# A change to a kernel

A Trainium2 kernel in raw Bass. Each change is traced through the code before it is run; then its result is given, and at the end why.

## The inputs

From the reference program:

~~~python
D_MODEL = 1024
BATCH = 1
SEQ = 256
DEPTH = 2
MIX_WIDTH = D_MODEL
POOL_WIDTH = MIX_WIDTH // 2
POOL_WINDOWS = (2, 4, 8, 16)
POOL_GROUPS = len(POOL_WINDOWS)
POOL_GC = POOL_WIDTH // POOL_GROUPS
N_HEADS = 4
QK_NOPE = 128
QK_ROPE = 64
V_HEAD = 128
QK_HEAD = QK_NOPE + QK_ROPE
MLA_WIDTH = N_HEADS * V_HEAD
Q_LORA = 384
KV_LORA = 256
ROPE_THETA = 10000.0
SOFTMAX_SCALE = 1.0 / math.sqrt(QK_HEAD)
Q_BLOCK = 128
IN_COLS = POOL_WIDTH + Q_LORA + KV_LORA + QK_ROPE
D_FF = 2816
N_SUBLAYERS = 3
EPS = 1e-6
DEPTH_2 = 1
D_MIX = D_MODEL
D_SSM = D_MIX // 2
D_ATTN = D_MIX - D_SSM
SSM_GROUP = 16
N_SSM_GROUPS = D_SSM // SSM_GROUP
SSM_STATE = 64
DT_MIN = 1e-3
DT_MAX = 1e-1
HEAD_DIM = 64
N_HEADS_2 = D_ATTN // HEAD_DIM
MOBA_BLOCK = 256
MOBA_TOPK = 3
Q_CHUNK = 16
D_FF_2 = -(-8 * D_MODEL // (3 * 256)) * 256
RMS_EPS = 1e-6
_first_inputs = second_inputs
_narrow_inputs = second_inputs
_drawn_inputs = setup_inputs
def setup_inputs(seed=0):
    out = dict(first_inputs(seed))
    for name, value in second_inputs(seed + 1).items():
        if name != "x":
            out[name + "_2"] = value
    return out
def setup_inputs(seed=0):
    import zlib
    import numpy as np
    out = dict(_drawn_inputs(seed))
    spreads = {}
    factors = {'q_a_norm': 3.371, 'ssm_a_re_2': 2.887}
    for name, (base, spread) in spreads.items():
        noise = np.random.default_rng([zlib.crc32(name.encode()), seed]).standard_normal(out[name].shape)
        drawn = base * np.exp(spread * noise) if base else spread * noise
        out[name] = __import__('jax').numpy.asarray(drawn.astype(out[name].dtype))
    for name, factor in factors.items():
        out[name] = (out[name] * factor).astype(out[name].dtype)
    return out
~~~

## The kernel

This version passes the check below. Parts that the changes do not touch are left out, as marked.

~~~python
import math
from contextlib import ExitStack
import numpy as np
import concourse.bass as bass
from concourse import mybir
F32 = mybir.dt.float32
F32R = mybir.dt.float32r
I32 = mybir.dt.int32
ALU = mybir.AluOpType
ACT = mybir.ActivationFunctionType
AX = mybir.AxisListType
P = 128
D = 1024
S = 256
TT = S // P
KC = D // P
FF = 2816
FB = FF // P
DEPTH = 2
NFFN = 2 * DEPTH + 1
EPS = 1e-6
HEADS = 4
POOLG = 4
QCH, KVCH = 3, 2
# ... lines 25 to 42 left out
C_FREQ, C_SIGN, C_ARE, C_AIM, C_DT, C_ID = 0, 1, 2, 18, 34, 50
# ... lines 44 to 49 left out
L_ADA, L_NORM, L_PSC, L_QN, L_KVN, L_N = 0, 72, 96, 100, 103, 105
# ... lines 51 to 57 left out
def split_two_pi(parts, bits):
    rest, out = TWO_PI, []
    for n in range(parts):
        if n == parts - 1:
            out.append(float(np.float32(rest)))
        else:
            scale = 2.0 ** (bits - 1 - math.floor(math.log2(rest)))
# ... lines 65 to 67 left out
class Steps:
    def __init__(self, engine, sem):
        self.engine, self.sem, self.n = engine, sem, 0
    def did(self, instruction):
        instruction.then_inc(self.sem, 1)
        self.n += 1
    def settle(self):
        self.engine.wait_ge(self.sem, self.n)
    def then(self, instruction):
        self.did(instruction)
        self.settle()
def program(nc, x_in, positions, consts, cols, rows, ada, ffn_gu, ffn_dn, mix_w, mix2_w, out):
    ctx = ExitStack()
    with ctx:
        def sem(name):
            return ctx.enter_context(nc.semaphore(name))
        def bank(name):
            return ctx.enter_context(nc.psum_tensor(name, [P, 512], F32))
        def sb(stack, name, shape, dt=F32):
            return stack.enter_context(nc.sbuf_tensor(name, shape, dt))
        x = sb(ctx, "x", [P, KC, S])
        xn = sb(ctx, "xn", [P, TT, D])
        sq_x = xn[:, :, :].rearrange("p t d -> p (t d)").rearrange("p (c s) -> p c s", c=KC)
        x_tok = x[:, :, :].rearrange("p c s -> p (c s)").rearrange("p (t d) -> p t d", t=TT)
        hT = sb(ctx, "hT", [P, KC, S])
# ... lines 93 to 96 left out
        zero = sb(ctx, "zero", [P, 16], F32R)
# ... lines 98 to 109 left out
        ones = sb(ctx, "ones", [P, P])
        tiny = sb(ctx, "tiny", [P, 2])
# ... lines 112 to 116 left out
        rms = sb(ctx, "rms", [P, 2])
        rstd = sb(ctx, "rstd", [P, 2])
# ... lines 119 to 129 left out
        ident = cst[:, C_ID:C_ID + P]
# ... lines 131 to 147 left out
        ma = sb(ctx, "ma", [P, 2, S])
# ... lines 149 to 151 left out
        rmsT = sb(ctx, "rmsT", [P, S])
        rstdT = sb(ctx, "rstdT", [P, S])
# ... lines 154 to 219 left out
        gu_bank = [bank("gu_bank0"), bank("gu_bank1")]
        yb = [bank(f"y_bank{n}") for n in range(4)]
        tb = [bank("t_bank0"), bank("t_bank1")]
        zb = [*gu_bank, *tb]
        x_loaded, c_act_loaded, masks_loaded, pos_loaded, lc_loaded, c_loaded = (
            sem("x_loaded"), sem("c_act_loaded"), sem("masks_loaded"), sem("pos_loaded"), sem("lc_loaded"), sem("c_loaded"))
        pro_loaded = [sem(f"pro_loaded{n}") for n in range(PRO)]
        ada_loaded = [sem(f"ada_loaded{n}") for n in range(STAGES)]
        mod_step = sem("mod_step")
        c_act_ready, one_each_set, parts_ps, parts_out, cols_ps, cols_used, sum0_done = (
            sem("c_act_ready"), sem("one_each_set"), sem("parts_ps"), sem("parts_out"), sem("cols_ps"), sem("cols_used"), sem("sum0_done"))
        gu_loaded = [sem("gu_loaded0"), sem("gu_loaded1")]
        dn_loaded = [sem("dn_loaded0"), sem("dn_loaded1")]
        unit_loaded = [sem(f"unit_loaded{n}") for n in range(RING)]
        wg_loaded, rows_loaded, stored = sem("wg_loaded"), [sem("row_loaded0"), sem("row_loaded1")], sem("stored")
        dve_step, act_step, pool_step = sem("dve_step"), sem("act_step"), sem("pool_step")
        ones_set, c_ready, bbd_done = sem("ones_set"), sem("c_ready"), sem("bbd_done")
        prep_act, prep_args, prep_dve = sem("prep_act"), sem("prep_args"), sem("prep_dve")
        mod_done, gg_done = sem("mod_done"), sem("gg_done")
        x_ready, sq_done, part_done, ss_ps, rms_ready, t_ready = sem("x_ready"), sem("sq_done"), sem("part_done"), sem("ss_ps"), sem("rms_ready"), sem("t_ready")
        fsq_done, fpart_done, fss_ps, fms_ready, frms_ready, xf_ready, xf_ps, x_tok_copied = (
            sem("fsq_done"), sem("fpart_done"), sem("fss_ps"), sem("fms_ready"), sem("frms_ready"), sem("xf_ready"), sem("xf_ps"), sem("x_tok_copied"))
        x_tok_ready, tok_rooted, xn_ready, tr_ready, hT_ready = sem("x_tok_ready"), sem("tok_rooted"), sem("xn_ready"), sem("tr_ready"), sem("hT_ready")
        hT_hi_done, hT_lo_done = sem("hT_hi_done"), sem("hT_lo_done")
        gu_hi_done, gu_lo_done, dn_hi_done, dn_lo_done = sem("gu_hi_done"), sem("gu_lo_done"), sem("dn_hi_done"), sem("dn_lo_done")
        gu1_hi_half = sem("gu1_hi_half")
        gu_ps, silu_done, prod_done, act_hi_done, act_done, dn_used, y_ps = (
            sem("gu_ps"), sem("silu_done"), sem("prod_done"), sem("act_hi_done"), sem("act_done"), sem("dn_used"), sem("y_ps"))
        tile_ps, tile_out, wout_done, mix_done = sem("tile_ps"), sem("tile_out"), sem("wout_done"), sem("mix_done")
        w_hi_done, w_lo_done = sem("w_hi_done"), sem("w_lo_done")
        sq_ready, lat_ss, lat_rooted, lat_done = sem("sq_ready"), sem("lat_ss"), sem("lat_rooted"), sem("lat_done")
        kr_turned, kr_ps, kr_ready, qr_ready, diff_ready = sem("kr_turned"), sem("kr_ps"), sem("kr_ready"), sem("qr_ready"), sem("diff_ready")
        sc_ps, sm_done, negm_ready, p_ready, pn_ready = sem("sc_ps"), sem("sm_done"), sem("negm_ready"), sem("p_ready"), sem("pn_ready")
        lift_ready, win_ps, win_out, near_zero, near_ps, near_out, near_done, u_out = (
            sem("lift_ready"), sem("win_ps"), sem("win_out"), sem("near_zero"), sem("near_ps"), sem("near_out"), sem("near_done"), sem("u_out"))
        bu_ps, bu_used, states_done, c_ps, v_used = sem("bu_ps"), sem("bu_used"), sem("states_done"), sem("c_ps"), sem("v_used")
        gelu_done, glu_ps, sig_done, glu_done, sq2_done, ssm_ss, ssm_rooted, mix2_done = (
            sem("gelu_done"), sem("glu_ps"), sem("sig_done"), sem("glu_done"), sem("sq2_done"), sem("ssm_ss"), sem("ssm_rooted"), sem("mix2_done"))
        sc2_ps, sm2_done, negm2_done, p2_done, pt_ps, pt_out, o_ps, o_done, o_rooted, on_done, ot_ps, kz_zero = (
# ... lines 259 to 264 stand in the diff
        def tok(t):
            return slice(P * t, P * (t + 1))
        def half_block(h):
            return slice(KC * P * h, KC * P * (h + 1))
        def mod_slot(q):
            if STAGES <= q < PRO:
# ... lines 271 to 284 left out
        def split_used(l, m):
            if m < SPLITS - KC:
                q = ZT + 8
                return tile_ps, TILES * l + [*range(1, ZT + 1), ZT + 3, ZT + 6, q, q + HEADS, q + HEADS + POOLG + TT][m]
# ... lines 289 to 302 left out
        def y_part(dc, mixer):
            if mixer or dc < 4:
                return yb[dc // 2][:, S * (dc % 2):S * (dc % 2 + 1)]
            return (*yb[2:], *tb)[dc - 4][:, 0:S]
        def ss_bank(kt):
            return (tb[1] if kt % 3 == 2 else gu_bank[0])[:, 0:S]
        def bank_full(dc, mixer):
            return dc - dc % 2 + 2 if mixer or dc < 4 else dc + 1
# ... lines 311 to 316 stand in the diff
        NORMS = 3 * DEPTH
        HT_TOK = KC * (NORMS + 1)
        Y_TOK = KC * NORMS
        @block.sync
        def _(sp_):
# ... lines 322 to 336 left out
            def units(src, at, which, used):
                for n in which:
                    if n >= RING:
                        sp_.wait_ge(*used(n - RING))
                    sp_.dma_start(ring[:, n % RING, :], src[at + n])\
# ... lines 342 to 363 left out
            sp_.dma_start(c_row[:, :], rows[0:1].to_broadcast([P, D])).then_inc(c_loaded, 16)
            sp_.dma_start(cst[:, :], consts[:, :]).then_inc(masks_loaded, 16)
            sp_.wait_ge(ss_ps, 1)
            sp_.dma_start(pos_i, positions.to_broadcast([P, S])).then_inc(pos_loaded, 16)
# ... lines 368 to 392 left out
            for n, to in enumerate((row_b, gate_b)):
                sp_.dma_start(to[:, :], rows[n + 1:n + 2].to_broadcast([P, D])).then_inc(rows_loaded[n], 16)
            ffn_loads(4 * FB)
            for t in range(TT):
                for b in range(2):
                    sp_.wait_ge(x_tok_ready, 2 * TT + 2 * t + b + 1)
                    sp_.dma_start(out.rearrange("(t p) d -> p t d", p=P)[:, t, half(b)], x_tok[:, t, half(b)]).then_inc(stored, 16)
            sp_.wait_ge(stored, 16 * 2 * TT)
        @block.gpsimd
        def _(pool):
            step = Steps(pool, pool_step)
            pool.memset(ones[:, :], 1.0).then_inc(ones_set, 1)
            pool.memset(tiny[:, 0:1], EPS).then_inc(ones_set, 1)
            pool.memset(zero[:, :].bitcast(F32), 0.0).then_inc(ones_set, 1)
            pool.memset(tiny[:, 1:2], EPS * EPS).then_inc(ones_set, 1)
# ... lines 408 to 421 left out
            t1 = ma[:, 0, :].rearrange("p (s h) -> p s h", h=16)
            t2 = ma[:, 1, :].rearrange("p (s h) -> p s h", h=16)
            wide = [P, ST, 16]
            for r, (fr, fi, op) in enumerate(((bre, bim, ALU.subtract), (bim, bre, ALU.add))):
                step.did(pool.tensor_tensor(t1, fr, cre[:, :].unsqueeze(2).to_broadcast(wide), ALU.mult))
                step.then(pool.tensor_tensor(t2, fi, cim[:, :].unsqueeze(2).to_broadcast(wide), ALU.mult))
# ... lines 428 to 430 left out
            for n, (src, sign) in enumerate(((c_re, 1.0), (c_im, -1.0))):
                for g in range(2):
                    rows_ = slice(64 * g, 64 * g + 64)
                    step.then(pool.tensor_scalar(cz[rows_, n, :, g, :], src[rows_], sign, None, ALU.mult))
# ... lines 435 to 437 left out
            pool.wait_ge(tile_ps, TILES * DEPTH + 3)
            pool.memset(near[:, :, :, :], 0.0).then_inc(near_zero, 1)
            pool.wait_ge(near_zero, 1)
            for h in range(HEADS2):
                pool.memset(kz[64 * (1 - h % 2):64 * (2 - h % 2), h, :], 0.0).then_inc(kz_zero, 1)
# ... lines 443 to 461 stand in the diff
            def clear(bank_):
                pe.matmul(bank_[:, :], zero[:, 0:1].to_broadcast([P, P]), zero[:, 0:1].to_broadcast([P, 512]), start=True, stop=False)
            def busy(count):
                for _ in range(count):
                    pe.matmul(gu_bank[1][:, 0:S], ones[:, :], cst[:, C_ID:C_ID + S], start=True, stop=True)
            def transposes():
                for t in range(TT):
                    for c in range(KC):
                        if c % 4 == 0:
                            pe.wait_ge(xn_ready, 2 * t + c // 4 + 1)
                        last = pe.transpose(yb[c // 2][:, S * (c % 2) + P * t:S * (c % 2) + P * (t + 1)], xn[:, t, tok(c)], ident)
                        if t == TT - 1 and c % 2:
# ... lines 474 to 481 left out
            def product(to, w):
                for c in range(KC):
                    last = passes(to, [a[:, tok(c)] for a in w], (hT_hi[:, c, :], hT_lo[:, c, :]), c == 0, c == KC - 1)
# ... lines 485 to 509 left out
            def by_chunk(kt, targets, chunks=range(KC)):
                for c in chunks:
                    pe.wait_ge(hT_hi_done, KC * kt + c + 1)
                    if c < KC - 1:
# ... lines 514 to 517 left out
                        pe.wait_ge(hT_lo_done, KC * kt + c + 1)
                        for to, w, _, _, _ in targets:
                            pe.matmul(to, w(c)[0], hT_lo[:, c, :], start=False, stop=False)
                    else:
                        pe.wait_ge(hT_lo_done, KC * kt + c + 1)
                        for to, w, _, final, signal in targets:
                            last = passes(to, w(c), (hT_hi[:, c, :], hT_lo[:, c, :]), False, final)
                            if signal is not None:
                                last.then_inc(signal, 1)
# ... lines 527 to 529 left out
            def ffn(f, pair):
# ... lines 531 to 584 left out
                kt = 3 * (f // 2) + 2 * (f % 2)
# ... lines 586 to 611 left out
            def mixer(l):
# ... lines 613 to 647 left out
                pe.matmul(yb[2][:, 0:S], fold, rot[:, 0, 0, :], start=True, stop=True).then_inc(kr_ps, 1)
# ... lines 649 to 657 left out
                for g, sums in enumerate((sumA[:, 0], sumB[:, 0], sumA[:, 2], sumB[:, 2])):
                    to = tile_bank()
                    pe.matmul(to[:, 0:S], ring[:, POOL_UNIT % RING, tok(g)], sums[:, PADT:PADT + S], start=True, stop=True).then_inc(tile_ps, 1)
# ... lines 661 to 700 left out
                def head_out(h, turned_at):
# ... lines 702 to 704 left out
                    pe.matmul(to[:, P:S], v[:, 1, tok(h)], pT[:, h, S:S + P], start=False, stop=True).then_inc(tile_ps, 1)
# ... lines 706 to 746 left out
            pe.wait_ge(rms_ready, 1)
            clear(gu_bank[0])
# ... lines 749 to 755 left out
            first_products(KC - 3)
            parts(KC - 1)
            part_columns(KC - 1)
            first_products(KC - 2)
            first_products(KC - 1)
            for l in range(DEPTH):
# ... lines 762 to 780 stand in the diff
            busy(3)
            sums_of_both()
            base = TILES * DEPTH
            def input_weights(which):
                for n, u in enumerate(which):
                    for r in range(2):
                        for k in range(LIFT):
                            last = pe.transpose(yb[2 * n + r][:, tok(k)], bbk[:, r, k, 4 * u:4 * u + 4, :].rearrange("p s c -> p (s c)"), ident)
                        last.then_inc(win_ps, 1)
            pe.wait_ge(lift_ready, 1)
# ... lines 791 to 802 stand in the diff
                pe.wait_ge(tile_out, base + 3)
                for u in range(UT):
                    for r in range(2):
                        for s in range(4):
                            last = pe.matmul(tb[0][group(s), P * u:P * (u + 1)], bbk[:, r, 0, 4 * u + s, :], czk[:, r, 0:LIFT, 4 * u + s, :],
                                             start=r == 0, stop=r == 1)
                last.then_inc(near_ps, 1)
            def value_unit(m):
                pe.wait_ge(tile_out, base + 12)
                w = split_unit(DEPTH, 12 + m)
                for c in (2 * m, 2 * m + 1):
                    for t in range(TT):
                        last = passes(zb[t][:, :], (hT_hi[:, c, tok(t)], hT_lo[:, c, tok(t)]), [a[:, half(c % 2)] for a in w], c == 0, c == KC - 1)
# ... lines 816 to 819 left out
            def inputs():
                pe.wait_ge(win_out, 2 * UT)
                pe.wait_ge(u_out, UT)
                for u in range(UT):
                    for r in range(2):
                        for j in range(LIFT):
                            for s in range(4):
                                last = pe.matmul(yb[s][:, P * u + MT * r:P * u + MT * (r + 1)], win[group(s), r, u, LIFT - 1 - j, :],
# ... lines 828 to 847 left out
            def scores(h):
# ... lines 849 to 854 left out
                pe.matmul(to[:, 0:P], q2[:, h // 2, tok(0)], kz[:, h, 0:P], start=True, stop=False)
                pe.matmul(to[:, 0:P], ident, tri, start=False, stop=True)
                pe.matmul(to[:, P:P + S], q2[:, h // 2, tok(1)], kz[:, h, :], start=True, stop=False)
                pe.matmul(to[:, S:S + P], ident, tri, start=False, stop=True).then_inc(sc2_ps, 1)
            def turn2(h):
                pe.wait_ge(p2_done, 2 * h + 2)
                for c in range(3):
                    last = pe.transpose(head_bank(h)[:, tok(c)], pm2[:, h % 4, tok(c)], ident)
                last.then_inc(pt_ps, 1)
            def head_out2(h):
                pe.wait_ge(pt_out, h + 1)
                pe.wait_ge(tile_out, base + 14)
                cols_ = slice(HD2 * h, HD2 * (h + 1))
                pe.matmul(zb[0][:, cols_], pT2[:, h % 4, 0:P], v2[:, 0, cols_], start=True, stop=True)
                pe.matmul(zb[1][:, cols_], pT2[:, h % 4, P:S], v2[:, 0, cols_], start=True, stop=False)
# ... lines 870 to 875 stand in the diff
            pe.wait_ge(win_out, 2 * UT)
            for c in range(KC):
                pe.wait_ge(xf_ready, c + 1)
                for t in range(TT):
                    last = pe.transpose(yb[2 * t + c // 4][:, tok(c % 4)], x[:, c, tok(t)], ident)
# ... lines 881 to 910 left out
            def pair(stage, p):
                stage(2 * p)
                stage(2 * p + 1)
            def w_half(i, t):
                w = split_unit(DEPTH, 16 + i)
                pe.wait_ge(mix2_done, i // 2 + 1)
                for b in range(2):
                    last = passes(mix_bank[2 * t + b][:, :], (hT_hi[:, i, tok(t)], hT_lo[:, i, tok(t)]), [a[:, half(b)] for a in w], i == 0, i == KC - 1)
                    if i == KC - 1:
                        last.then_inc(y_ps, 1)
                if t == TT - 1 and i < KC - 1:
                    last.then_inc(wout_done, 1)
            def heads_onto_partitions():
                for t in range(TT):
                    pe.wait_ge(on_done, t + 1)
                    for c in range(4):
                        last = pe.transpose(yb[c // 2][:, S * (c % 2) + P * t:S * (c % 2) + P * (t + 1)], xn[:, t, 512 + P * c:512 + P * (c + 1)], ident)
                        if t == TT - 1 and c % 2:
                            last.then_inc(ot_ps, 1)
            for e in range(UT):
                glu(e)
            value_unit(3)
            ssm_sums()
            pair(scores, 0)
# ... lines 935 to 949 stand in the diff
                w_half(i, 1)
            heads_onto_partitions()
            for i in (3, 4):
                for t in range(TT):
                    w_half(i, t)
            for t in range(TT):
                for i in (5, 6, 7):
                    w_half(i, t)
            busy(6)
# ... lines 959 to 961 left out
        def _(act):
            step = Steps(act, act_step)
            eps = tiny[:, 0:1]
            def table(func):
                step.then(act.activation(junk[:, :], eps, func))
            def squares(kt):
                for c in range(KC):
                    if kt:
                        act.wait_ge(x_ready, KC * (kt - 1) + c + 1)
                    else:
                        act.wait_ge(x_loaded, 16)
                    act.activation(sq_x[:, c, :], x[:, c, :], ACT.Square).then_inc(sq_done, 1)
                    if kt == NORMS:
# ... lines 975 to 981 stand in the diff
                    act.wait_ge(t_ready, KC * kt + c + 1)
                    act.activation(hT_hi[:, c, :], hT[:, c, :], ACT.Identity, bias=mods[:, KC + c:KC + c + 1]).then_inc(hT_hi_done, 1)
            def tok_norm(t):
                a, b = ss[:, 2 * t:2 * t + 1], ss[:, 2 * t + 1:2 * t + 2]
                act.wait_ge(x_tok_ready, 2 * t + 1)
                step.then(act.activation(xn[:, t, half(0)], x_tok[:, t, half(0)], ACT.Square, accum_out=a))
                step.did(act.activation(a, a, ACT.Identity, bias=eps, scale=1.0 / D))
                act.wait_ge(x_tok_ready, 2 * t + 2)
                step.then(act.activation(xn[:, t, half(1)], x_tok[:, t, half(1)], ACT.Square, accum_out=b))
                act.activation(rms[:, t:t + 1], b, ACT.Sqrt, bias=a, scale=1.0 / D).then_inc(tok_rooted, 1)
            def tok_scaled(gain):
                def hi(n):
                    act.activation(hT_hi[:, ht_step(n), :], hT[:, ht_step(n), :], ACT.Copy).then_inc(hT_hi_done, 1)
                for j in (0, 2):
                    act.wait_ge(tr_ready, j + 1)
                    written = []
                    for c in (2 * j, 2 * j + 1):
                        step.did(act.activation(hT[:, c, :], yb[j][:, S * (c % 2):S * (c % 2 + 1)], ACT.Copy, scale=gain[:, c:c + 1]))
# ... lines 1000 to 1016 left out
            def split2(m):
                split_unit(DEPTH, m, m, split_used2(m - (2 * SLOTS if m > 21 else SLOTS)) if m >= 5 and m not in (19, 20) else None)
# ... lines 1019 to 1021 left out
            def split_block1(f):
                act.wait_ge(gu_loaded[1], 8 * FB * f + 16)
                for h, signal in enumerate((gu1_hi_half, gu_hi_done)):
                    act.activation(gu_hi[:, 1, h, :, :].rearrange("p c n -> p (c n)"), raw_gu[:, 1, half_block(h)], ACT.Copy).then_inc(signal, 1)
            def ffn(f, before_last=None, beside=lambda n: None):
# ... lines 1027 to 1037 left out
                def silu(n):
# ... lines 1039 to 1042 left out
                    act.activation(sg[:, b, :], gu_bank[b][:, 0:S], ACT.Silu).then_inc(silu_done, 1)
# ... lines 1044 to 1057 left out
            def mixer(l):
# ... lines 1059 to 1065 left out
                def softmax(h):
# ... lines 1067 to 1074 left out
                for n in range(ZT):
# ... lines 1076 to 1085 left out
                    if n in (3, 5):
                        a, chunks = ((0, QCH), (1, KVCH))[n // 5]
                        act.wait_ge(lat_ss, 2 * l + a + 1)
                        act.activation(lat_rms[:, a, :], yb[a][:, 0:S], ACT.Sqrt, bias=eps, scale=1.0 / (P * chunks)).then_inc(lat_rooted, 1)
# ... lines 1090 to 1123 left out
            def parts_to_rows(c):
# ... lines 1125 to 1127 left out
                act.activation(mod_parts[:, c % 2, :], yb[c % 2][:, 0:S], ACT.Copy).then_inc(parts_out, 1)
            def first_shifted(c):
                act.wait_ge(t_ready, c + 1)
                act.activation(hT_hi[:, c, :], hT[:, c, :], ACT.Identity, bias=mods[:, KC + c:KC + c + 1]).then_inc(hT_hi_done, 1)
# ... lines 1132 to 1162 left out
            for l in range(DEPTH):
# ... lines 1164 to 1170 left out
                root(3 * l + 1)
# ... lines 1172 to 1174 left out
                root(3 * l + 2)
# ... lines 1176 to 1179 left out
                else:
                    ffn(2 * l + 1)
                    split2(0)
                    split2(1)
                    act.wait_ge(dn_used, (FB - 1) * (2 * l + 1) + FB - 2)
                    split2(2)
                    act.wait_ge(lc_loaded, 16 * DEPTH + 16)
                table(ACT.Sqrt)
                squares(3 * l + 3)
                if l < DEPTH - 1:
                    root(3 * l + 3)
                    shifted(3 * l + 3)
            def input_weights(n):
                act.wait_ge(win_ps, n + 1)
                act.activation(win[:, n % 2, n // 2, :, :].rearrange("p k n -> p (k n)"), yb[n % 4][:, :], ACT.Copy).then_inc(win_out, 1)
# ... lines 1195 to 1201 stand in the diff
            for c in range(KC):
                act.wait_ge(t_ready, KC * NORMS + c + 1)
                act.activation(hT_hi[:, c, :], hT[:, c, :], ACT.Copy).then_inc(hT_hi_done, 1)
            split2(3)
            def tokens_out(n):
                act.wait_ge(xf_ps, 1)
                act.activation(x_tok[:, n // 2, half(n % 2)], yb[n][:, :], ACT.Copy).then_inc(x_tok_copied, 1)
            def by_place(a):
                return a.rearrange("p (m j) -> p j m", j=LIFT)
            def gelu(u):
                act.wait_ge(c_ps, u + 1)
                act.activation(by_place(y2[:, u, :]), tb[u % 2][:, 0:S].rearrange("p (j m) -> p j m", j=LIFT), ACT.Gelu_apprx_tanh).then_inc(gelu_done, 1)
            base = TILES * DEPTH
            split2(4)
            for n in range(12):
# ... lines 1217 to 1219 left out
                src = zb[n if n < 4 else n % 2]
                if n < 4:
                    act.activation(u2[:, n, :].rearrange("p (j m) -> p j m", j=LIFT), by_place(src[:, 0:S]), ACT.Copy).then_inc(u_out, 1)
                    act.wait_ge(u_out, n + 1)
                    act.sem_inc(tile_out, 1)
                elif n < 8:
                    act.activation(q2[:, n % 4, :], src[:, 0:S], ACT.Copy).then_inc(tile_out, 1)
# ... lines 1227 to 1239 left out
                if n == 4:
                    act.wait_ge(near_zero, 1)
                    act.wait_ge(near_ps, 1)
                    for s in range(4):
                        rows_ = slice(32 * s, 32 * s + 32)
                        act.activation(near[rows_, :, :, rows_].rearrange("p u k c -> p (u k) c"),
                                       tb[0][rows_, :].rearrange("p (n c) -> p n c", c=32), ACT.Copy).then_inc(near_out, 1)
                if 0 < n < 11:
                    split2(n + SLOTS + 1)
            def softmax(h):
# ... lines 1250 to 1258 left out
            def pair(stage, p):
                stage(2 * p)
                stage(2 * p + 1)
            gelu(2)
            split2(15)
            gelu(3)
            table(ACT.Sigmoid)
            split2(16)
            for e in range(UT):
                act.wait_ge(glu_ps, e - e % 2 + 2)
                act.activation(gated[:, e, :], yb[2 + e // 2][:, S * (e % 2):S * (e % 2 + 1)], ACT.Sigmoid, bias=lc[:, B_GLU + e:B_GLU + e + 1]).then_inc(sig_done, 1)
                if e == 1:
                    split2(17)
            for e in range(UT):
                act.wait_ge(glu_done, e + 1)
                act.activation(sq2[:, e, :], gated[:, e, :], ACT.Square).then_inc(sq2_done, 1)
            table(ACT.Sqrt)
            for t in range(TT):
                act.wait_ge(tile_ps, base + 13 + t)
                act.activation(v2[:, t, :], zb[t][:, :], ACT.Copy).then_inc(tile_out, 1)
            act.wait_ge(ssm_ss, 1)
# ... lines 1280 to 1290 stand in the diff
            pair(turned_out, 3)
            table(ACT.Sqrt)
            for t in range(TT):
                act.wait_ge(o_done, t + 1)
                step.then(act.activation(xn[:, t, 512:1024], xn[:, t, 0:512], ACT.Square, accum_out=ss[:, t:t + 1]))
                act.activation(rms[:, t:t + 1], ss[:, t:t + 1], ACT.Sqrt, bias=eps, scale=1.0 / 512).then_inc(o_rooted, 1)
            for m in range(20, 24):
                split2(m)
            def post_norm(n, t, banks):
# ... lines 1300 to 1303 left out
                step.did(act.activation(a, a, ACT.Identity, bias=eps, scale=1.0 / D))
# ... lines 1305 to 1308 left out
                act.activation(rms[:, t:t + 1], b, ACT.Sqrt, bias=a, scale=1.0 / D).then_inc(post_rooted, 1)
# ... lines 1310 to 1312 left out
            for t in range(TT):
# ... lines 1314 to 1321 left out
        def _(dve):
# ... lines 1323 to 1345 left out
            def shifts(l, m):
                k, at = 3 * l + m, L_ADA + 3 * KC * m + KC
                dve.wait_ge(mod_step, summed_at("m", k))
                dve.tensor_tensor(mods[:, KC:2 * KC], mod_raw[:, k, KC:2 * KC], lc[:, at:at + KC], ALU.add).then_inc(mod_done, 1)
            def gate(l, m):
                k, at = 3 * l + m, L_ADA + 3 * KC * m + 2 * KC
                dve.wait_ge(mod_step, summed_at("g", k))
                step.then(dve.tensor_tensor(gg[:, :], mod_raw[:, k, 2 * KC:3 * KC], lc[:, at:at + KC], ALU.add))
                dve.tensor_scalar(gg[:, :], gg[:, :], 1.0 if m == 1 else 0.5, None, ALU.mult).then_inc(gg_done, 1)
            def partial(kt, n):
                a, b = ((0, 1), (2, 3), (0, 2))[n]
                if n < 2:
                    dve.wait_ge(sq_done, KC * kt + b + 1)
                else:
                    step.settle()
                last = dve.tensor_tensor(sq_x[:, a, :], sq_x[:, a, :], sq_x[:, b, :], ALU.add)
# ... lines 1362 to 1365 left out
            def partial_weighted(n):
                a, b = ((0, 1), (2, 3), (0, 2))[n]
                if n < 2:
                    dve.wait_ge(fsq_done, b + 1)
                else:
                    step.settle()
                last = dve.tensor_tensor(hT[:, a, :], hT[:, a, :], hT[:, b, :], ALU.add)
                if n < 2:
                    step.did(last)
                else:
# ... lines 1376 to 1382 stand in the diff
                dve.wait_ge(hT_hi_done, KC * kt + c + 1)
                dve.scalar_tensor_tensor(hT_lo[:, c, :], hT[:, c, :], mods[:, KC + c:KC + c + 1], hT_hi[:, c, :].bitcast(F32), ALU.add, ALU.subtract)\
# ... lines 1385 to 1392 stand in the diff
            def tok_norm(t):
                dve.wait_ge(tok_rooted, t + 1)
                step.then(dve.reciprocal(rstd[:, t:t + 1], rms[:, t:t + 1]))
                for b in range(2):
                    dve.tensor_scalar(xn[:, t, half(b)], x_tok[:, t, half(b)], rstd[:, t:t + 1], None, ALU.mult).then_inc(xn_ready, 1)
            def tok_scaled(gain):
                def whole(j):
                    dve.wait_ge(tr_ready, j + 1)
                    for c in (2 * j, 2 * j + 1):
                        dve.tensor_scalar(hT[:, c, :], yb[j][:, S * (c % 2):S * (c % 2 + 1)], gain[:, c:c + 1], None, ALU.mult).then_inc(hT_ready, 1)
                def lo(n):
                    dve.wait_ge(hT_hi_done, HT_TOK + n + 1)
                    chunks = ht_step(n)
                    dve.tensor_tensor(hT_lo[:, chunks, :], hT[:, chunks, :], hT_hi[:, chunks, :].bitcast(F32), ALU.subtract).then_inc(hT_lo_done, 1)
# ... lines 1407 to 1429 left out
            def ffn(f, pair, beside, before_last, between):
# ... lines 1431 to 1434 left out
                def product(n):
                    b = n % 2
                    dve.wait_ge(silu_done, base + n + 1)
                    dve.tensor_tensor(prod[:, b, :], sg[:, b, :], gu_bank[b][:, S:2 * S], ALU.mult).then_inc(prod_done, 1)
# ... lines 1439 to 1466 left out
            def residual(k):
                dve.wait_ge(gg_done, k + 1)
                for c in range(KC):
                    dve.wait_ge(y_ps, KC * k + bank_full(c, k % 3 == 1))
                    dve.scalar_tensor_tensor(x[:, c, :], y_part(c, k % 3 == 1), gg[:, c:c + 1], x[:, c, :], ALU.mult, ALU.add).then_inc(x_ready, 1)
# ... lines 1472 to 1482 left out
            def mixer(l):
# ... lines 1484 to 1487 left out
                def root(a):
                    dve.wait_ge(lat_rooted, 2 * l + a + 1)
                    step.then(dve.reciprocal(lat_rms[:, a, :], lat_rms[:, a, :]))
                def latent(a):
                    first, count, at = ((0, QCH, L_QN), (QCH, KVCH, L_KVN))[a]
# ... lines 1493 to 1506 left out
                def rope_key_out():
                    dve.wait_ge(kr_ps, l + 1)
                    step.settle()
                    for g in range(2):
                        rows_ = slice(64 * g, 64 * g + 64)
                        dve.tensor_copy(krz[rows_, g, :], yb[2][rows_, 0:S]).then_inc(kr_ready, 1)
# ... lines 1513 to 1536 left out
                def masked(h):
                    dve.wait_ge(sc_ps, HEADS * l + h + 1)
                    dve.tensor_tensor(pm[:, h, :], zb[(ZT + 18 + h) % 4][:, 0:384], mask, ALU.add).then_inc(sm_done, 1)
# ... lines 1540 to 1548 left out
                def mixed(c):
                    dve.wait_ge(tile_out, base + (ZT + 8 + HEADS + c + 1 if c < POOLG else TILES - (5, 3, 1, 0)[c - POOLG]))
                    dve.tensor_tensor(hT_lo[:, c, :], hT[:, c, :], hT_hi[:, c, :].bitcast(F32), ALU.subtract).then_inc(mix_done, 1)
# ... lines 1552 to 1595 left out
            def rope_turns():
# ... lines 1597 to 1600 left out
                turn_into(sq_x[:, 0, :], sq_x[:, 1, :], sq_x[:, 2, :], sq_x[:, 5, :]).then_inc(prep_args, 1)
# ... lines 1602 to 1679 left out
            def decays():
                step.did(dve.memset(decay[:, :, 0:1], 0.0))
                dve.tensor_copy(decay[:, :, 1:MT], decay4.unsqueeze(2).to_broadcast([P, ST, MT - 1])).then_inc(lift_ready, 1)
# ... lines 1683 to 1705 left out
            def first_beside(l):
                first = first_col("g", 3 * l)
# ... lines 1708 to 1721 left out
            def second_beside(l):
                first = first_col("g", 3 * l + 2)
# ... lines 1724 to 1736 left out
            def first_sums():
                for n, (a, b) in enumerate(((0, 2), (4, 6))):
                    dve.wait_ge(sq_done, 4 * n + 4)
                    step.did(dve.tensor_tensor(sq_x[:, a:a + 2, :], sq_x[:, a:a + 2, :], sq_x[:, b:b + 2, :], ALU.add))
                step.settle()
                dve.tensor_tensor(sq_x[:, 0:2, :], sq_x[:, 0:2, :], sq_x[:, 4:6, :], ALU.add).then_inc(sum0_done, 1)
            def first_chunk(c):
# ... lines 1744 to 1746 left out
                dve.tensor_tensor(mods[:, KC + c:KC + c + 1], got[:, 1:2], lc[:, L_ADA + KC + c:L_ADA + KC + c + 1], ALU.add).then_inc(cols_used, 1)
# ... lines 1748 to 1779 left out
            for l in range(DEPTH):
# ... lines 1781 to 1795 left out
                    split_block1(2 * l + 2, 1)
                    normed(3 * l + 3)
                else:
                    ffn(2 * l + 1, True, second_beside(l), final_gains, lambda: split(DEPTH, 0, 0))
                    split(DEPTH, 1, 1)
# ... lines 1801 to 1823 stand in the diff
            dve.wait_ge(xf_ps, 1)
            for n in (2, 3):
                dve.tensor_copy(x_tok[:, n // 2, half(n % 2)], yb[n][:, :]).then_inc(x_tok_copied, 1)
            def maxima(h):
                dve.wait_ge(sc2_ps, h + 1)
                step.did(dve.reduce_max(rmax2[:, h, 0:1], head_bank(h)[:, 0:P], axis=AX.X))
                step.then(dve.reduce_max(rmax2[:, h, 1:2], head_bank(h)[:, P:P + S], axis=AX.X))
                dve.tensor_scalar(negm2[:, h, :], rmax2[:, h, :], -HD2 ** -0.5, None, ALU.mult).then_inc(negm2_done, 1)
            def near_skip():
                for u in range(UT):
                    dve.wait_ge(near_out, 4)
                    dve.scalar_tensor_tensor(near[:, u, 0, :], ident, lc[:, B_SKIP + u:B_SKIP + u + 1], near[:, u, 0, :], ALU.mult, ALU.add).then_inc(near_done, 1)
            def scan(u):
                dve.wait_ge(bu_ps, 1)
                for s in range(4):
                    bu = yb[s][:, P * u:P * (u + 1)].rearrange("p (r n) -> p r n", r=2)
                    for to, table in ((ma, ecos), (mb, esin)):
                        dve.tensor_tensor(to[:, :, MT * s:MT * (s + 1)], bu, table[:, 4 * u + s, :].unsqueeze(1).to_broadcast([P, 2, MT]), ALU.mult).then_inc(bu_used, 1)
                dve.wait_ge(bu_used, 8 * (u + 1))
                step.did(dve.tensor_tensor(vin[:, 0, :], ma[:, 0, :], mb[:, 1, :], ALU.add))
                step.then(dve.tensor_tensor(vin[:, 1, :], ma[:, 1, :], mb[:, 0, :], ALU.subtract))
                size = decay[:, 4 * u:4 * u + 4, :].rearrange("p s m -> p (s m)")
                for r in range(2):
                    step.did(dve.tensor_tensor_scan(ysc[:, r, :], size, vin[:, r, :], 0.0, ALU.mult, ALU.add))
# ... lines 1848 to 1854 left out
                dve.tensor_tensor(mc[:, u % 2, 0, :], ma[:, 0, :], mb[:, 1, :], ALU.subtract).then_inc(states_done, 1)
                dve.tensor_tensor(mc[:, u % 2, 1, :], ma[:, 1, :], mb[:, 0, :], ALU.add).then_inc(states_done, 1)
                dve.wait_ge(states_done, 2 * u + 2)
            def mix_halves(src, c):
                pair = slice(c, c + 2)
                step.then(dve.tensor_copy(hT_hi[:, pair, :], src[:, pair, :]))
                dve.tensor_tensor(hT_lo[:, pair, :], src[:, pair, :], hT_hi[:, pair, :].bitcast(F32), ALU.subtract).then_inc(mix2_done, 1)
# ... lines 1862 to 1874 left out
            scan(3)
            lo(14)
            lo(15)
            lo(16)
            for e in range(UT):
# ... lines 1880 to 1898 stand in the diff
            maxima(7)
            dve.wait_ge(p2_done, 2 * HEADS2)
            step.then(dve.reciprocal(prec2[:, :, :], psum2[:, :, :]))
            dve.wait_ge(o_ps, HEADS2)
            for t in range(TT):
                dve.tensor_tensor(xn[:, t, 0:512].rearrange("p (h n) -> p h n", n=HD2), zb[t][:, :].rearrange("p (h n) -> p h n", n=HD2),
                                  prec2[:, t, :].unsqueeze(2).to_broadcast([P, HEADS2, HD2]), ALU.mult).then_inc(o_done, 1)
            for t in range(TT):
                dve.wait_ge(o_rooted, t + 1)
                step.then(dve.reciprocal(rstd[:, t:t + 1], rms[:, t:t + 1]))
                dve.tensor_scalar(xn[:, t, 512:1024], xn[:, t, 0:512], rstd[:, t:t + 1], None, ALU.mult).then_inc(on_done, 1)
            lo(20)
            for j in range(2):
                dve.wait_ge(ot_ps, j + 1)
                for c in (2 * j, 2 * j + 1):
                    step.did(dve.tensor_scalar(hT[:, UT + c, :], yb[j][:, S * (c % 2):S * (c % 2 + 1)], lc[:, B_ATT + c:B_ATT + c + 1], None, ALU.mult))
                step.settle()
                mix_halves(hT, UT + 2 * j)
# ... lines 1917 to 1943 left out
def kernel(**inputs):
# ... lines 1945 to 1948 left out
    def ffn_weights(kind):
        first = [a[f"ffn{n}_w_{kind}"][l] for l in range(DEPTH) for n in (1, 2)]
# ... lines 1951 to 1956 left out
    for kind, k in MOD_ORDER:
        l, m = divmod(k, 3)
        w = a["ada_w"][l].T.reshape(9, KC, P, D)
        for part in (3 * m + 1, 3 * m) if kind == "m" else (3 * m + 2,):
            if k == 0 and kind == "m":
                first = a["ada_w"][0][:, D * part:D * (part + 1)].reshape(KC, P, KC, P)
# ... lines 1963 to 2019 left out
    rows = np.stack([a["c"][0], a["g_post_mix_2"][0], a["g_post_ffn_2"][0]])
# ... lines 2021 to 2031 left out
~~~

## The check

Each version is built for the chip and then run in the instruction-level simulator with its race detector on. The run must end, and the outputs must be finite and agree with the reference within bounds. A version can fail by a data race, a semaphore race, a deadlock, NaN or inf, wrong values, a read of memory that it has not written, or a refusal by the build. The simulator fills memory that was never written with NaN and refuses most reads of bytes that still belong to an earlier tile.

## Change 1, to the kernel above

~~~diff
--- before.py
+++ after.py
@@ -259,6 +259,7 @@
             sem("sc2_ps"), sem("sm2_done"), sem("negm2_done"), sem("p2_done"), sem("pt_ps"), sem("pt_out"), sem("o_ps"), sem("o_done"),
             sem("o_rooted"), sem("on_done"), sem("ot_ps"), sem("kz_zero"))
         post_sq, post_rooted = sem("post_sq"), sem("post_rooted")
+        norm_diag, norm_rows, last_rows, last_rows_out = sem("norm_diag"), sem("norm_rows"), sem("last_rows"), sem("last_rows_out")
         block = ctx.enter_context(nc.Block())
         def half(b):
             return slice(512 * b, 512 * (b + 1))
@@ -311,6 +312,8 @@
         def head_bank(h):
             return (*tb, *yb[:2])[h % 4]
         mix_bank = (*yb[2:], *tb)
+        diag, last_diag = (a[:, :].rearrange("p (t n) -> p t n", t=TT) for a in (rstdT, rmsT))
+        rows_ps, mix_rows_ps, last_rows_ps = yb[3][:, 0:S], tb[1][:, S:2 * S], tb[1][:, 0:S]
         HT_STEPS = (0, 1, 2, 4, 6)
         def ht_step(n):
             return slice(HT_STEPS[n], (*HT_STEPS, KC)[n + 1])
@@ -443,19 +446,35 @@
                 pool.wait_ge(kz_zero, h + 1)
         @block.tensor
         def _(pe):
+            def token_sums(to, squares_, c, last):
+                for t in range(TT):
+                    done = pe.matmul(to[:, t:t + 1], squares_[:, c, tok(t)], ones[:, 0:1], start=False, stop=last and t == TT - 1)
+                return done
+            def clear_columns(to):
+                pe.matmul(to[:, 0:TT], zero[:, 0:1].to_broadcast([P, P]), zero[:, 0:1].to_broadcast([P, TT]), start=True, stop=False)
             def sums(kt):
                 to = ss_bank(kt)
                 if kt and kt % 3 != 2:
                     pe.wait_ge(prod_done, FB * (2 * (kt // 3) + (kt % 3 > 0)) - 1)
+                clear_columns(to)
                 for c in (4, 0, 5, 6, 7):
                     pe.wait_ge(*((sq_done, KC * kt + c + 1) if c else (part_done, kt)))
-                    last = pe.matmul(to, ones[:, :], sq_x[:, c, :], start=c == 4, stop=c == KC - 1)
+                    last = token_sums(to, sq_x, c, c == KC - 1)
                 last.then_inc(ss_ps, 1)
+            def rows(kt):
+                rows_for(rows_ps, diag, TT * (kt - 1), norm_rows)
+            def rows_for(to, src, first, signal):
+                for t in range(TT):
+                    pe.wait_ge(norm_diag, first + t + 1)
+                    last = pe.matmul(to[:, tok(t)], ones[:, :], src[:, t, :], start=True, stop=True)
+                last.then_inc(signal, 1)
             def sums_of_both():
+                for to in (ss_bank(NORMS), gu_bank[1]):
+                    clear_columns(to)
                 for w, c in ((0, 4), (0, 0), (1, 4), (0, 5), (1, 5), (1, 0), (0, 6), (1, 6), (0, 7), (1, 7)):
-                    to, squares_, ready, first = ((ss_bank(NORMS), sq_x, sq_done, KC * NORMS), (gu_bank[1][:, 0:S], hT, fsq_done, 0))[w]
+                    to, squares_, ready, first = ((ss_bank(NORMS), sq_x, sq_done, KC * NORMS), (gu_bank[1], hT, fsq_done, 0))[w]
                     pe.wait_ge(*((ready, first + c + 1) if c else (fpart_done, 1) if w else (part_done, NORMS)))
-                    last = pe.matmul(to, ones[:, :], squares_[:, c, :], start=c == 4, stop=c == KC - 1)
+                    last = token_sums(to, squares_, c, c == KC - 1)
                     if (w, c) == (0, KC - 1):
                         last.then_inc(ss_ps, 1)
                 last.then_inc(fss_ps, 1)
@@ -762,19 +781,24 @@
                 ffn(2 * l, l > 0)
                 sums_after_ffn(2 * l)
                 pe.wait_ge(masks_loaded, 16)
-                busy(7)
+                busy(2)
+                rows(3 * l + 1)
+                busy(3)
                 mixer(l)
                 pe.wait_ge(tile_out, TILES * (l + 1))
                 busy(4)
                 sums(3 * l + 2)
-                busy(6)
+                busy(2)
+                rows(3 * l + 2)
+                busy(3)
                 for bank_ in gu_bank:
                     clear(bank_)
                 ffn(2 * l + 1, True)
                 if l < DEPTH - 1:
                     sums_after_ffn(2 * l + 1)
-                    busy(6)
-                    pe.wait_ge(rms_ready, 3 * l + 4)
+                    busy(2)
+                    rows(3 * l + 3)
+                    busy(3)
                     for bank_ in gu_bank:
                         clear(bank_)
             pe.wait_ge(prod_done, FB * 2 * DEPTH)
@@ -791,12 +815,16 @@
             pe.wait_ge(x_ready, KC * NORMS)
             input_weights((0, 1))
             pe.wait_ge(fms_ready, 1)
-            busy(6)
+            busy(2)
+            rows_for(mix_rows_ps, diag, TT * (NORMS - 1), norm_rows)
+            busy(2)
             def col_tile(n):
                 if n >= 4:
                     pe.wait_ge(tile_out, base + (n - 3 if n < 6 else n - 1))
                 else:
                     pe.wait_ge(frms_ready, 1)
+                if n == 3:
+                    pe.wait_ge(last_rows_out, 1)
                 to = zb[n if n < 4 else n % 2]
                 product(to[:, 0:S], split_unit(DEPTH, n)).then_inc(tile_ps, 1)
             def near_weights():
@@ -870,6 +898,7 @@
                 pe.matmul(zb[1][:, cols_], pT2[:, h % 4, S:S + P], v2[:, 1, cols_], start=False, stop=True).then_inc(o_ps, 1)
             tiles = [(zb[n][:, 0:S], split_unit(DEPTH, n)) for n in range(3)]
             by_chunk(NORMS, [(to, lambda c, w=w: [a[:, tok(c)] for a in w], True, True, tile_ps) for to, w in tiles])
+            rows_for(last_rows_ps, last_diag, TT * NORMS, last_rows)
             pe.wait_ge(win_out, 4)
             input_weights((2, 3))
             col_tile(3)
@@ -935,15 +964,15 @@
             pair(scores, 1)
             pair(turn2, 0)
             pair(scores, 2)
+            pair(head_out2, 0)
             pair(turn2, 1)
-            pair(head_out2, 0)
             pair(scores, 3)
+            pair(head_out2, 1)
             pair(turn2, 2)
-            pair(head_out2, 1)
             w_half(0, 0)
             w_half(1, 0)
+            pair(head_out2, 2)
             pair(turn2, 3)
-            pair(head_out2, 2)
             w_half(2, 0)
             pair(head_out2, 3)
             for i in range(3):
@@ -975,7 +1004,10 @@
                         act.activation(hT[:, c, :], x[:, c, :], ACT.Square, scale=lc[:, B_FIN + c:B_FIN + c + 1]).then_inc(fsq_done, 1)
             def root(kt):
                 act.wait_ge(ss_ps, kt + 1)
-                act.activation(rmsT[:, :], ss_bank(kt), ACT.Sqrt, bias=eps, scale=1.0 / D).then_inc(rms_ready, 1)
+                if kt == 0:
+                    act.activation(rmsT[:, :], ss_bank(kt), ACT.Sqrt, bias=eps, scale=1.0 / D).then_inc(rms_ready, 1)
+                else:
+                    act.activation(rms[:, :], ss_bank(kt)[:, 0:TT], ACT.Sqrt, bias=eps, scale=1.0 / D).then_inc(rms_ready, 1)
             def shifted(kt):
                 act.wait_ge(mod_done, kt)
                 for c in range(KC):
@@ -1195,7 +1227,7 @@
             act.wait_ge(gu_lo_done, 4 * FB)
             act.wait_ge(ones_set, 4)
             act.wait_ge(fms_ready, 1)
-            act.activation(ma[:, 1, :], ma[:, 0, :], ACT.Sqrt, bias=tiny[:, 1:2], scale=1.0 / D).then_inc(frms_ready, 1)
+            act.activation(ma[:, 1, 0:TT], ma[:, 0, 0:TT], ACT.Sqrt, bias=tiny[:, 1:2], scale=1.0 / D).then_inc(frms_ready, 1)
             root(NORMS)
             for n in range(4):
                 input_weights(n)
@@ -1280,11 +1312,11 @@
             act.activation(rmsT[:, :], yb[2][:, 0:S], ACT.Sqrt, bias=eps, scale=1.0 / 512).then_inc(ssm_rooted, 1)
             table(ACT.Exp)
             pair(softmax, 0)
+            pair(softmax, 1)
             pair(turned_out, 0)
-            pair(softmax, 1)
+            split2(18)
+            pair(softmax, 2)
             pair(turned_out, 1)
-            pair(softmax, 2)
-            split2(18)
             split2(19)
             pair(softmax, 3)
             pair(turned_out, 2)
@@ -1376,7 +1408,14 @@
                     last.then_inc(fpart_done, 1)
             def root(kt):
                 dve.wait_ge(rms_ready, kt + 1)
-                step.then(dve.reciprocal(rstdT[:, :], rmsT[:, :]))
+                if kt == 0:
+                    step.then(dve.reciprocal(rstdT[:, :], rmsT[:, :]))
+                    return
+                step.then(dve.reciprocal(rstd[:, :], rms[:, :]))
+                diagonals(last_diag if kt == NORMS else diag, rstd)
+            def diagonals(to, by):
+                for t in range(TT):
+                    dve.tensor_scalar(to[:, t, :], ident, by[:, t:t + 1], None, ALU.mult).then_inc(norm_diag, 1)
             def scaled(kt, c, by):
                 dve.scalar_tensor_tensor(hT[:, c, :], x[:, c, :], gs[:, c:c + 1], by, ALU.mult, ALU.mult).then_inc(t_ready, 1)
             def shifted_lo(kt, c):
@@ -1385,8 +1424,9 @@
                    .then_inc(hT_lo_done, 1)
             def normed(kt):
                 root(kt)
+                dve.wait_ge(norm_rows, kt)
                 for c in range(KC):
-                    scaled(kt, c, rstdT[:, :])
+                    scaled(kt, c, rows_ps)
                     if c:
                         shifted_lo(kt, c - 1)
                 shifted_lo(kt, KC - 1)
@@ -1801,23 +1841,28 @@
                     residual(3 * l + 2)
                     split(DEPTH, 2, 2)
             dve.wait_ge(ss_ps, NORMS + 1)
-            step.then(dve.tensor_scalar(ma[:, 1, :], ss_bank(NORMS), EPS, None, ALU.mult))
+            step.then(dve.tensor_scalar(ma[:, 1, 0:TT], ss_bank(NORMS)[:, 0:TT], EPS, None, ALU.mult))
             dve.wait_ge(fss_ps, 1)
-            dve.tensor_tensor(ma[:, 0, :], gu_bank[1][:, 0:S], ma[:, 1, :], ALU.add).then_inc(fms_ready, 1)
+            dve.tensor_tensor(ma[:, 0, 0:TT], gu_bank[1][:, 0:TT], ma[:, 1, 0:TT], ALU.add).then_inc(fms_ready, 1)
             dve.wait_ge(frms_ready, 1)
-            step.then(dve.reciprocal(ma[:, 1, :], ma[:, 1, :]))
+            step.then(dve.reciprocal(ma[:, 1, 0:TT], ma[:, 1, 0:TT]))
+            diagonals(diag, ma[:, 1, 0:TT])
+            root(NORMS)
+            dve.wait_ge(norm_rows, NORMS)
             def mix_lo(c):
                 dve.wait_ge(hT_hi_done, KC * NORMS + c + 1)
                 dve.tensor_tensor(hT_lo[:, c, :], hT[:, c, :], hT_hi[:, c, :].bitcast(F32), ALU.subtract).then_inc(hT_lo_done, 1)
             for c in range(KC):
-                scaled(NORMS, c, ma[:, 1, :])
+                scaled(NORMS, c, mix_rows_ps)
                 if c:
                     mix_lo(c - 1)
             mix_lo(KC - 1)
             def lo(m):
                 split(DEPTH, m, m)
             lo(3)
-            root(NORMS)
+            dve.wait_ge(last_rows, 1)
+            dve.tensor_copy(rstdT[:, :], last_rows_ps).then_inc(last_rows_out, 1)
+            dve.wait_ge(last_rows_out, 1)
             for c in range(KC):
                 dve.scalar_tensor_tensor(x[:, c, :], x[:, c, :], lc[:, B_FIN + c:B_FIN + c + 1], rstdT[:, :], ALU.mult, ALU.mult).then_inc(xf_ready, 1)
             lo(4)
@@ -1880,19 +1925,20 @@
                 dve.wait_ge(sig_done, e + 1)
                 dve.tensor_tensor(gated[:, e, :], gated[:, e, :], y2[:, e, :], ALU.mult).then_inc(glu_done, 1)
             lo(17)
-            for h in range(4):
-                maxima(h)
+            maxima(0)
+            maxima(1)
             dve.wait_ge(ssm_rooted, 1)
             step.then(dve.reciprocal(rstdT[:, :], rmsT[:, :]))
+            maxima(2)
+            maxima(3)
             dve.wait_ge(tile_ps, TILES * DEPTH + 14)
             for j in range(2):
                 for c in (2 * j, 2 * j + 1):
                     step.did(dve.scalar_tensor_tensor(gated[:, c, :], gated[:, c, :], lc[:, B_SSM + c:B_SSM + c + 1], rstdT[:, :], ALU.mult, ALU.mult))
                 step.settle()
                 mix_halves(gated, 2 * j)
-                if j == 0:
-                    maxima(4)
-                    maxima(5)
+            maxima(4)
+            maxima(5)
             lo(18)
             lo(19)
             maxima(6)
~~~

### Trace

1. The hunks in order:
 - Four semaphores are added: `norm_diag`, `norm_rows`, `last_rows`, `last_rows_out`.
 - `diag` aliases `rstdT` and `last_diag` aliases `rmsT`. Row banks are `yb[3][:, 0:S]`, `tb[1][:, S:2*S]` and `tb[1][:, 0:S]`.
 - PE: `sums` and `sums_of_both` leave two token columns in gu_bank[0], tb[1] or gu_bank[1]. `rows` and `rows_for` are new.
 - PE layers: `rows(kt)` stands between `busy` calls, and the `rms_ready` wait is removed.
 - PE tail: mix rows, a `last_rows_out` wait for n == 3, last rows, reordered attention pairs.
 - ACT: `root` writes `rms[:, :]` for kt > 0, the `ma` root is two columns wide, and softmax, turned_out and split2(18) are reordered.
 - DVE: `root`, `diagonals`, `normed`, tail norms, and maxima reordered.

2. Arithmetic of the sums. `pe.matmul(to[:, t:t + 1], squares_[:, c, tok(t)], ones[:, 0:1], ...)` gives lhsT.T @ rhs, so output partition m holds the sum over 128 features of token 128t+m. Five calls (c = 4, 0, 5, 6, 7) cover all features, since c = 0 holds the partial of 0 to 3. Root gives sqrt(sum/D + eps) in `rms[:, t]`. With `diag[k, t, n] = ident[k, n] * rstd[k, t]`, ones.T @ diag puts rstd of token 128t+n on every partition. That equals the old broadcast row.

3. Do the two interleaved columns lose accumulation? `clear_columns` is one matmul with start=True on columns 0:2 over 128 partitions. It clears the bank's bits and sets those two columns' bits. All later ones have start=False. The Trainium skill's PSUM page says that such a matmul adds where the bit is set, so both columns add onto zero. The last stop flag lands only on column 1; the same page says last_mm has no observable effect on hardware, so there column 0 is complete too. In `sums_of_both` the groups are in different banks, and no start=True falls between the two clears and the last sum.

4. Is the clear too early? It now precedes the sq_done wait. For kt = 1 it follows prod_done >= 21, so product n = 20, the last on gu_bank[0], is done. For kt = 3 the value is 43, again n = 20 of the second FFN. For kt = 2 the bank is tb[1], after `pe.wait_ge(tile_out, TILES * (l + 1))`. At the end it follows prod_done 88. No reader is open. Is sums(0) affected, where root(0) still reads S columns? The part_done wait uses kt, and norm 0 has its own `sum0_done`; the PE code for it is left out, but `first_sums` is its producer, so `sums` serves kt >= 1.

5. Counts. norm_diag gains 2 per norm: 2, 4, ..., 10 after kt = 5, 12 after the mix diagonals, 14 after the last. `rows(1)` waits 1, 2; `rows(3)` waits 5, 6; `rows(5)` waits 9, 10; mix waits 11, 12; last (first = 12) waits 13, 14. norm_rows is 1 to 5, then 6 = NORMS. `dve.wait_ge(norm_rows, kt)` matches. Each semaphore has one incrementing engine.

6. Is `diag` overwritten while PE reads it? DVE writes kt+1's diagonals after `norm_rows >= kt`, which PE raises on its last row matmul. In the tail, `rstdT` is rewritten by `tensor_copy` after norm_rows 6 and last_rows 1. `last_diag` (rmsT) is read by PE before last_rows; ACT next writes rmsT after `ssm_ss`, which PE raises later. `rstd` is settled by step.then before use. `rms` for kt+1 is written only after sums that depend on residuals following the DVE read for kt. `ident` is in cst; DVE's wait on masks_loaded is in lines left out, but the rope preparation on DVE needs cst.

7. Is `yb[3]` free? For kt = 1, residual reads yb[3] for dc = 5; sums need all squares, which need x_ready for every chunk, and norm_diag follows. For kt = 2, the mixer residual reads yb[3] for dc 6, 7, ordered the same way. While DVE reads `rows_ps` for chunk 7, PE may already run chunk products. The FFN gate and up products use gu_bank; y products need an activation that needs all eight chunks. Mixer tiles go to zb, and the printed latent and rope banks are yb[0], yb[1], yb[2]. Any opening clear of yb[3] would be in lines left out, so only part of this closes on print.

8. Removed `rms_ready` wait before `clear(gu_bank)`: rows(3l+3) waits norm_diag, which DVE raises after rms_ready 3l+4. The protection stays transitively. For the mixer, rows(3l+1) adds the same.

9. Operands. `scaled` has x in SBUF and one PSUM tensor, within VectorE's limit of one PSUM input. `tensor_copy` from PSUM to SBUF is legal. `ss_bank(kt)[:, 0:TT]` slices a 256-column AP. Writes to PSUM are PE only.

10. Tail. DVE reads gu_bank[0] after ss_ps 7, then gu_bank[1] after fss_ps. PE's busy(2) on gu_bank[1] follows fms_ready. ACT then reads gu_bank[0] in root(NORMS), before any hT_hi increment, so tile 0 cannot overwrite it. DVE root(NORMS) waits rms_ready 7, raised after frms_ready without needing DVE. mix_rows in tb[1] is written after residuals have read dc = 7. Products 0, 1, 2 use gu0, gu1, tb0, so DVE can read tb[1].

11. Does the last-row write meet a read of mix rows? `by_chunk` first waits hT_lo_done for chunk 7, and mix_lo(7) follows all `scaled` calls. col_tile(3), which writes tb[1], waits last_rows_out. DVE reaches that copy after lo(3); ACT reaches split2(3) after its eight hi copies, and m = 3 has no used-wait. No cycle.

12. Attention, by engine. PE: scores 01, 23, turn 01, scores 45, out 01, turn 23, scores 67, out 23, turn 45, w(0,0), w(1,0), out 45, turn 67, w(2,0), out 67. ACT: softmax 01, 23, turned 01, split 18, softmax 45, turned 23, split 19, softmax 67, turned 45, turned 67. DVE: maxima 0-3, both mix_halves, maxima 4, 5, lo 18, lo 19, maxima 6, 7.
 Walk: turned 01 needs turn 01, which needs p2_done 4, given. Scores 45 reuse tb after turned 01. Softmax 45 needs maxima 4, 5; DVE waits there only on ssm_rooted and tile_ps +14, both earlier. Turned 23 needs turn 23; out 01 before it needs pt_out 2. DVE lo(19) precedes maxima 6, and ACT's split 19 comes before softmax 67. Turned 45 comes after softmax 67, whose scores were issued before turn 45. No cycle.

13. Buffers there. pT2[h%4]: turned_out(4) follows turn2(4), which PE runs after head_out2(0). pm2[0]: softmax(4) follows scores(4), after turn2(0). split2(18): n = 1 calling m = SLOTS+2 = 5 gives SLOTS = 3, so it waits on unit 15, value_unit(3), already issued. w_half(…, 0) uses yb[2], yb[3], not a head bank. Conditions inside scores (849-854) and turned_out are left out; the new order satisfies the natural ones.

14. Weighing. Counts, banks, aliases and orders agree. The riskiest new access is DVE's read of `rows_ps` in yb[3] beside PE's chunk products. It closes on the printed targets, with a residue in left-out clears. Less likely is an unseen wait in the attention. A pass is expected; the first alternative would be a race on yb[3].

Verdict before the run: it passes the check (chance of passing: 80 in 100).

### Result

The version passed the check. It also gave the right result on a Trainium2 chip.

## Why change 1 passed

A near version failed with a data race:

~~~text
PsumBankConflict: PSUM bank conflict (core 0): DVE READ(t_bank0) and the earlier PE WRITE(t_bank0) both use PSUM bank 6, partitions 0-31, and nothing orders them: the earlier instruction is PE instruction #7928 and engine DVE is only synchronized with PE instructions through #7866.
Prior Instruction I-9637 :  PE Matmult out=[dt.float32@t_bank0_set:[[512, 128], [1, 256]]] in=[dt.float32r@hT_hi_set+1536:[[2048, 128], [1, 256]], dt.float32r@dn_lo_set+1792:[[3072, 128], [1, 128]]] start_tensor_calc=False stop_tensor_calc=False tile_size=(128, 128) tile_position=(0, 0) 
[cut]
~~~

From that version to this one (the hunks that bear on the fault; one other is left out):

~~~diff
--- before.py
+++ after.py
@@ -314,5 +314,5 @@
         mix_bank = (*yb[2:], *tb)
         diag, last_diag = (a[:, :].rearrange("p (t n) -> p t n", t=TT) for a in (rstdT, rmsT))
-        rows_ps, mix_rows_ps, last_rows_ps = yb[3][:, 0:S], tb[1][:, S:2 * S], tb[0][:, S:2 * S]
+        rows_ps, mix_rows_ps, last_rows_ps = yb[3][:, 0:S], tb[1][:, S:2 * S], tb[1][:, 0:S]
         HT_STEPS = (0, 1, 2, 4, 6)
         def ht_step(n):
@@ -463,14 +463,10 @@
                 last.then_inc(ss_ps, 1)
             def rows(kt):
+                rows_for(rows_ps, diag, TT * (kt - 1), norm_rows)
+            def rows_for(to, src, first, signal):
                 for t in range(TT):
-                    pe.wait_ge(norm_diag, TT * (kt - 1) + t + 1)
-                    last = pe.matmul(rows_ps[:, tok(t)], ones[:, :], diag[:, t, :], start=True, stop=True)
-                last.then_inc(norm_rows, 1)
-            def rows_of_both():
-                for n, (to, src, signal) in enumerate(((mix_rows_ps, diag, norm_rows), (last_rows_ps, last_diag, last_rows))):
-                    for t in range(TT):
-                        pe.wait_ge(norm_diag, TT * (NORMS - 1 + n) + t + 1)
-                        last = pe.matmul(to[:, tok(t)], ones[:, :], src[:, t, :], start=True, stop=True)
-                    last.then_inc(signal, 1)
+                    pe.wait_ge(norm_diag, first + t + 1)
+                    last = pe.matmul(to[:, tok(t)], ones[:, :], src[:, t, :], start=True, stop=True)
+                last.then_inc(signal, 1)
             def sums_of_both():
                 for to in (ss_bank(NORMS), gu_bank[1]):
@@ -821,5 +817,5 @@
             pe.wait_ge(fms_ready, 1)
             busy(2)
-            rows_of_both()
+            rows_for(mix_rows_ps, diag, TT * (NORMS - 1), norm_rows)
             busy(2)
             def col_tile(n):
@@ -828,4 +824,6 @@
                 else:
                     pe.wait_ge(frms_ready, 1)
+                if n == 3:
+                    pe.wait_ge(last_rows_out, 1)
                 to = zb[n if n < 4 else n % 2]
                 product(to[:, 0:S], split_unit(DEPTH, n)).then_inc(tile_ps, 1)
@@ -901,4 +899,5 @@
             tiles = [(zb[n][:, 0:S], split_unit(DEPTH, n)) for n in range(3)]
             by_chunk(NORMS, [(to, lambda c, w=w: [a[:, tok(c)] for a in w], True, True, tile_ps) for to, w in tiles])
+            rows_for(last_rows_ps, last_diag, TT * NORMS, last_rows)
             pe.wait_ge(win_out, 4)
             input_weights((2, 3))
@@ -1861,7 +1860,8 @@
             def lo(m):
                 split(DEPTH, m, m)
+            lo(3)
             dve.wait_ge(last_rows, 1)
-            step.then(dve.tensor_copy(rstdT[:, :], last_rows_ps))
-            lo(3)
+            dve.tensor_copy(rstdT[:, :], last_rows_ps).then_inc(last_rows_out, 1)
+            dve.wait_ge(last_rows_out, 1)
             for c in range(KC):
                 dve.scalar_tensor_tensor(x[:, c, :], x[:, c, :], lc[:, B_FIN + c:B_FIN + c + 1], rstdT[:, :], ALU.mult, ALU.mult).then_inc(xf_ready, 1)
~~~

The weak spot is the last row broadcast, `last_rows_ps`, which shares a PSUM bank with input tiles. The message fixes the rule: a DVE read and a PE write in one bank and the same partitions need an order, even at different columns. The PSUM page agrees.

The near version put `last_rows_ps` at `tb[0][:, S:2 * S]` and filled it in `rows_of_both`, before `by_chunk`. Tile 2 goes to `zb[2]`, which is `tb[0]`, columns 0 to 255. The message names a PE Matmult into `t_bank0` with `hT_hi_set+1536`, chunk 6, and DVE synchronized only through PE instruction #7866, while the write is #7928. The DVE read is `step.then(dve.tensor_copy(rstdT[:, :], last_rows_ps))`, the printed DVE read of that bank at this point: `last_rows` had been raised before those products, and PE waited for no end of the copy.

Here the rows lie in `tb[1][:, 0:S]`, which tiles 0 to 2 do not use, and are written after `by_chunk`. By then PE has waited for `hT_lo_done` of chunk 7, so every `scaled` read of `mix_rows_ps` in that bank is over. Tile 3 is the next printed writer of `tb[1]`; `pe.wait_ge(last_rows_out, 1)` holds it until the copy completes. The wait closes no cycle: the copy needs `last_rows` and `lo(3)`, and neither needs tile 3.

The trace in hindsight. The forecast was right. Steps 10 and 11 decided it: products 0, 1 and 2 leave `tb[1]` alone, `by_chunk` ends behind `mix_lo(7)`, and tile 3 waits for `last_rows_out`.

Step 12 is false in "DVE waits there only on ssm_rooted and tile_ps +14": the maxima on that path also wait for `sc2_ps`, values 3 to 6. PE issues those scores first, so no cycle follows.

Step 14 ranked `rows_ps` in `yb[3]` riskiest, while the near run broke on the last rows. The result settles its doubt about clears in left-out lines, and the unseen conditions in `scores` and `turned_out`, for the simulator. Steps 7, 12 and 13 rested partly on left-out lines; step 4 inferred that `sums` serves only later norms.

To carry over. When a row result is parked in the spare columns of a PSUM bank, list every matmul into that bank from the write to the end of the other engine's read, and find the wait that holds the next one back.
